# A change to a kernel

A Trainium2 kernel in raw Bass. Each change is traced through the code before it is run; then its result is given, and at the end why.

## The inputs

From the reference program:

~~~python
D_MODEL = 1024
BATCH = 1
SEQ = 256
DEPTH = 2
N_META = 16
Q_BLOCK = 128
ROPE_THETA = 500000.0
RMS_EPS = 1e-6
MLA_HEADS = 8
MLA_NOPE = 64
MLA_ROPE = 32
MLA_V = 64
MLA_Q_RANK = 384
MLA_KV_RANK = 256
DIFF_HEADS = 4
DIFF_DH = 64
DIFF_ROPE = DIFF_DH // 4
D_FF = -(-(8 * D_MODEL) // (3 * 256)) * 256
COL_Q_LAT = MLA_Q_RANK
COL_KV_LAT = MLA_KV_RANK
COL_K_ROPE = MLA_ROPE
COL_DIFF_Q = DIFF_HEADS * 2 * DIFF_DH
COL_DIFF_K = DIFF_HEADS * 2 * DIFF_DH
COL_DIFF_V = DIFF_HEADS * 2 * DIFF_DH
COL_GATE_A = D_MODEL
COL_GATE_B = D_MODEL
IN_COLS = COL_Q_LAT + COL_KV_LAT + COL_K_ROPE + COL_DIFF_Q + COL_DIFF_K + COL_DIFF_V + COL_GATE_A + COL_GATE_B
kernel_name = "hybrid_mla_diffattn_gated_block"
_drawn_inputs = setup_inputs
def setup_inputs(seed: int = 0) -> dict:
    key = jax.random.key(seed)
    ks = jax.random.split(key, 20)
    f32 = jnp.float32
    def w(k, shape, fan_in):
        return jax.random.normal(k, shape, f32) * (fan_in ** -0.5)
    def gain(k, shape):
        return 1.0 + 0.02 * jax.random.normal(k, shape, f32)
    return {
        "x": jax.random.normal(ks[0], (BATCH, SEQ, D_MODEL), f32),
        "meta_tokens": jax.random.normal(ks[1], (N_META, D_MODEL), f32),
        "norm_mix_pre": gain(ks[2], (DEPTH, D_MODEL)),
        "norm_mix_post": gain(ks[3], (DEPTH, D_MODEL)),
        "norm_ffn_pre": gain(ks[4], (DEPTH, D_MODEL)),
        "norm_ffn_post": gain(ks[5], (DEPTH, D_MODEL)),
        "w_in": w(ks[6], (DEPTH, D_MODEL, IN_COLS), D_MODEL),
        "mla_q_norm": gain(ks[7], (DEPTH, MLA_Q_RANK)),
        "mla_kv_norm": gain(ks[8], (DEPTH, MLA_KV_RANK)),
        "mla_w_uq": w(ks[9], (DEPTH, MLA_Q_RANK, MLA_HEADS * (MLA_NOPE + MLA_ROPE)), MLA_Q_RANK),
        "mla_w_ukv": w(ks[10], (DEPTH, MLA_KV_RANK, MLA_HEADS * (MLA_NOPE + MLA_V)), MLA_KV_RANK),
        "w_o_mla": w(ks[11], (DEPTH, MLA_HEADS * MLA_V, D_MODEL), MLA_HEADS * MLA_V),
        "diff_lambda": 0.1 * jax.random.normal(ks[12], (DEPTH, 4, DIFF_DH), f32),
        "diff_subln": gain(ks[13], (DEPTH, 2 * DIFF_DH)),
        "w_o_diff": w(ks[14], (DEPTH, DIFF_HEADS * 2 * DIFF_DH, D_MODEL), DIFF_HEADS * 2 * DIFF_DH),
        "w_out": w(ks[15], (DEPTH, D_MODEL, D_MODEL), D_MODEL),
        "w_gate_up": w(ks[16], (DEPTH, D_MODEL, 2 * D_FF), D_MODEL),
        "w_down": w(ks[17], (DEPTH, D_FF, D_MODEL), D_FF),
    }
def setup_inputs(seed=0):
    import zlib
    import numpy as np
    out = dict(_drawn_inputs(seed))
    spreads = {}
    factors = {'norm_ffn_post': 3.379,
     'mla_q_norm': 8.0,
     'mla_kv_norm': 7.302,
     'diff_lambda': 8.0,
     'diff_subln': 7.788}
    for name, (base, spread) in spreads.items():
        noise = np.random.default_rng([zlib.crc32(name.encode()), seed]).standard_normal(out[name].shape)
        drawn = base * np.exp(spread * noise) if base else spread * noise
        out[name] = __import__('jax').numpy.asarray(drawn.astype(out[name].dtype))
    for name, factor in factors.items():
        out[name] = (out[name] * factor).astype(out[name].dtype)
    return out
~~~

## The kernel

This version passes the check below. Parts that the changes do not touch are left out, as marked.

~~~python
import concourse.bass as bass
from concourse import mybir
from contextlib import ExitStack
import math
import numpy as np
P = 128
D_MODEL, SEQ, DEPTH, N_META = 1024, 256, 2, 16
TOK = SEQ + N_META
MLA_HEADS, NOPE, ROPE, MLA_V = 8, 64, 32, 64
Q_RANK, KV_RANK = 384, 256
DIFF_HEADS, DIFF_DH = 4, 64
DIFF_ROPE = DIFF_DH // 4
# ... lines 13 to 19 left out
QC, KVC = Q_RANK // P, KV_RANK // P
# ... lines 21 to 26 left out
RING, RAW, AHEAD, BANKS = 8, 4, 6, 4
EXTRA = 2
HI_AHEAD = AHEAD + 1
CH = [(0, 16), (16, 144), (144, 272)]
KEYS = [(0, 128), (128, 256), (256, 272)]
B0, B1, A0, A1 = 0, 272, 272, 416
HEAD_SUMS = 448
E_COLS = A0 + 2 * P
T_A0, T_B0, T_A1, T_B1, T_B2 = 0, 128, 256, 272, 400
PT_COLS = 416
UNITS = DIFF_HEADS + MLA_HEADS
MAPS = 2 * DIFF_HEADS + MLA_HEADS
PRODUCTS = DIFF_HEADS + MLA_HEADS // 2
# ... lines 40 to 46 stand in the diff
    return (UNITS - len(MOVED)) * l + (u if u < MOVED[0] else u - len(MOVED)) + 1
def products_to(u):
    return u + 1 if u < DIFF_HEADS else DIFF_HEADS + (u - DIFF_HEADS) // 2 + 1
def ends_product(u):
    return u < DIFF_HEADS or (u - DIFF_HEADS) % 2 == 1
def token_chunks(t0):
    return [c for c in CH if c[0] >= t0]
NORMS = 7
PRE_MIX, NQ, NKV, NDIFF, POST_MIX, PRE_FFN, POST_FFN = range(NORMS)
# ... lines 56 to 58 left out
ENDS = {"lat": [1] * 6, "dq": [1] * 4, "dk": [1] * 4, "dv": [1] * 4, "uq": [2, 2, 2], "ukv": [4, 4],
        "gate": [1] * 16, "oa": [2] * 4, "ob": [2] * 4, "out": [1] * 8, "gu": [1] * (2 * FC),
# ... lines 61 to 78 left out
class Plan:
    def __init__(self):
# ... lines 81 to 83 left out
        for l in range(DEPTH):
            order = [(n, i) for n in ("lat", "dq", "dk") for i in range(len(ends_of(l, n)))] + TURNS
            order += [(n, i) for n in ("gate", "oa", "ob", "out", "gu", "down") for i in range(len(ends_of(l, n)))]
# ... lines 87 to 102 left out
        self.bank, self.before = [], []
# ... lines 104 to 129 left out
def build_trunk(nc: bass.Bass, xT, x_rows, first_weights, weights, lam_in, consts, gain_rows, out):
# ... lines 131 to 134 left out
    with ctx:
        base = -(-nc.sbuf_base // 32) * 32
        def place(at, tensors):
            made = []
            for name, shape, dt in tensors:
                size = int(np.prod(shape[1:])) * (2 if dt == bf16 else 4)
                made.append(nc.alloc_sbuf_tensor_at(name, shape, dt, offset=at))
                at += -(-size // 32) * 32
            return made, at
        (w_raw, w_hi, w_lo, x_sb, hh, hl, y, rstd_h, rstd_q, acc, sq, rc_d, rs_d, rc_q, rs_q,
         cst, identb, maskb, small, pm_room, tres), at = place(base, [
# ... lines 146 to 155 left out
        (e_second,), _ = place(base + 4 * ((RAW + 2 * RING) * SLOT + GAIN_COLS + 4 * KC * TOK + 2 * TOK), [("e_second", [P, 2, A1], f32)])
# ... lines 157 to 159 left out
        lat_tmp_at = at - 4 * 3 * TOK
# ... lines 161 to 163 left out
        att0 = at
        (q_t, dqk, v_tok, gates), at = place(att0, [
            ("q_t", [P, MLA_HEADS, TOK], f32), ("dqk_t", [P, 8, TOK], f32),
            ("v_tok", [P, 3, 1024], f32), ("gates", [P, 16, TOK], f32)])
        gates_last_at = at - 4 * TOK
        k_t = nc.alloc_sbuf_tensor_at("k_t", [P, MLA_HEADS, TOK], f32, offset=base + 4 * ((RAW + 2 * RING) * SLOT + GAIN_COLS + 3 * KC * TOK))
        lat_at = at
        (lat_hi, lat_lo), at = place(lat_at, [("lat_hi", [P, QC + KVC, TOK], f32r), ("lat_lo", [P, QC + KVC, TOK], f32r)])
        (e_t, pt, ptm), _ = place(lat_at, [("e_t", [P, 2, E_COLS], f32), ("pt", [P, 2, N_META + PT_COLS], f32), ("ptm", [P, UNITS, 16], f32)])
        assert _ <= at
        v_at = at
        (kv_t, dv_t), at = place(v_at, [("kv_t", [P, MLA_HEADS, TOK], f32), ("dv_t", [P, DIFF_HEADS, TOK], f32)])
        (am_hi, am_lo, od), _ = place(v_at, [("am_hi", [P, 4, TOK], f32r), ("am_lo", [P, 4, TOK], f32r),
                                             ("od", [P, DIFF_HEADS, TOK], f32)])
        assert _ <= at
        (b_t,), at = place(at, [("b_t", [P, 4, TOK], f32)])
        (pt_a,), _ = place(base + 4 * ((RAW + 2 * RING) * SLOT + GAIN_COLS + 4 * KC * TOK + 6 * TOK), [("pt_a", [P, 2, N_META + PT_COLS], f32)])
        (pt_b0,), _ = place(lat_at + 4 * (2 * E_COLS + 2 * (N_META + PT_COLS) + 16 * UNITS), [("pt_b0", [P, N_META + PT_COLS], f32)])
        assert _ <= lat_at + 4 * 10 * TOK
        (pt_b1,), _ = place(lat_tmp_at + 4 * TOK, [("pt_b1", [P, N_META + PT_COLS], f32)])
        moved = nc.dram_tensor("moved", (DEPTH * len(MOVED) * A1, P), f32).ap()
# ... lines 185 to 229 left out
        def sem(name):
            return ctx.enter_context(nc.semaphore(name))
        piece_in = [sem(f"piece_in{q}") for q in range(len(PIECES))]
        rows_in, row_squared = sem("rows_in"), sem("row_squared")
        piece_hi, piece_lo = sem("piece_hi"), sem("piece_lo")
        raw_in = [sem(f"raw_in{i}") for i in range(RAW)]
        x_in = [sem(f"x_in{q}") for q in range(5)]
        id_in, tables_in, mask_in, lam_loaded, out_done = (sem(n) for n in ("id_in", "tables_in", "mask_in", "lam_loaded", "out_done"))
        hi_ready, lo_ready = sem("hi_ready"), sem("lo_ready")
        pe_done, tile_free, act_free = sem("pe_done"), sem("tile_free"), sem("act_free")
        dve_step = sem("dve_step")
        warm_ready, const_ready, lam_ready, lam_exp = sem("warm_ready"), sem("const_ready"), sem("lam_ready"), sem("lam_exp")
        sq_ready, sq_added = sem("sq_ready"), sem("sq_added")
        norm_sum, norm_std, norm_rec, norm_bc, norm_ready = (sem(n) for n in ("norm_sum", "norm_std", "norm_rec", "norm_bc", "norm_ready"))
        r_ready, h_hi, h_lo = sem("r_ready"), sem("h_hi_ready"), sem("h_lo_ready")
        lat_ready_hi = sem("lat_hi_ready")
        rope_in, rope_done, kr_ready, kr_copied = sem("rope_in"), sem("rope_done"), sem("kr_ready"), sem("kr_copied")
        k_copied, q_placed = sem("k_copied"), sem("q_placed")
        v_ready, v_copied = sem("v_ready"), sem("v_copied")
        v_padded, probs_padded = sem("v_padded"), sem("probs_padded")
# ... lines 250 to 256 stand in the diff
        od_summed = sem("od_summed")
        od_squared, od_ready, od_hi_ready, od_lo_ready = sem("od_squared"), sem("od_ready"), sem("od_hi_ready"), sem("od_lo_ready")
        sig_ready, mix_ready, mix_hi, mix_lo = sem("sig_ready"), sem("mix_ready"), sem("mix_hi"), sem("mix_lo")
        gain_rows_in, r_turned, r_tok_ready = sem("gain_rows_in"), sem("r_turned"), sem("r_tok_ready")
        r_sent = sem("r_sent")
        o_done, o_summed, o_biased, o_rooted, o_scaled, o_inverse, o_ready = (
            sem(n) for n in ("o_done", "o_summed", "o_biased", "o_rooted", "o_scaled", "o_inverse", "o_ready"))
        silu_done, ff_prod, ff_hi_ready, ff_lo_ready = sem("silu_done"), sem("ff_prod"), sem("ff_hi_ready"), sem("ff_lo_ready")
# ... lines 265 to 277 left out
        def maps_of(u):
            if u < DIFF_HEADS:
                return [(4, e_t[:, u % 2, :], 0), (5, e_second[:, u % 2, :], 2)]
            return [(4 + u % 2, e_t[:, u % 2, :], 0)]
        def probs_of(u):
            if u not in MOVED:
                return pt[:, u % 2, :]
            return pt_a[:, u % 2, :] if (u - MOVED[0]) // 2 % 2 == 0 else (pt_b0, pt_b1)[u % 2][:, :]
        def moved_rows(l, u):
            return moved[(moved_to(l, u) - 1) * A1:moved_to(l, u) * A1, :]
        def T0(l):
            return 0 if l < DEPTH - 1 else N_META
        def boundary_from(b):
            return N_META if b >= 2 * DEPTH - 1 else 0
        @block.sync
        def _(sp):
            def load(n, width, i=None, per=0):
                m = n if i is None else n + per * i
                if n >= FIRST + RAW:
                    sp.wait_ge(lo_ready, m - RAW + 1)
                src = weights[bass.ds(m * P, P), 0:width] if i is not None else weights[m * P:(m + 1) * P, 0:width]
                sp.dma_start(w_raw[:, n % RAW, 0:width], src).then_inc(raw_in[n % RAW], 16)
            for i, (a, b) in enumerate(PIECES):
                if a in (0, 1, 2, 4, 6):
                    q = X_OF[a]
                    xs = slice(GAIN_COLS + a * TOK if a else 0, GAIN_COLS + X_PARTS[q][1] * TOK)
                    sp.dma_start(x_sb[:, xs], xT[:, xs]).then_inc(x_in[q], 16)
                if i >= 2:
                    ws = slice(FIRST * P * a, FIRST * P * b)
                    sp.dma_start(w_first[:, ws], first_weights[:, ws]).then_inc(piece_in[i], 16)
# ... lines 308 to 310 left out
            sp.dma_start(x_tok[:, 1:3, :], x_rows[:, D_MODEL:].rearrange("p (c d) -> p c d", c=2)).then_inc(rows_in, 16)
            sp.dma_start(x_tok[0:N_META, 0, :], x_rows[0:N_META, 0:D_MODEL]).then_inc(rows_in, 16)
            load(7, SLOT)
            sp.dma_start(cst[:, 0:P], consts[:, 0:P]).then_inc(id_in, 16)
            sp.dma_start(cst[:, P:], consts[:, 512:C_ALL]).then_inc(tables_in, 16)
            sp.dma_start(stage, consts[:, P:512 + P].rearrange("p (a b) -> p a b", a=2)[:, :, 0:256]).then_inc(mask_in, 16)
            sp.dma_start(lam_raw, lam_in).then_inc(lam_loaded, 16)
            first = FIRST + RAW
            for l in range(DEPTH):
                d0 = plan.slot[l, "down", 0]
                end = d0 if l < DEPTH - 1 else plan.slots
                def send_probs(u):
                    sp.wait_ge(probs_turned, moved_to(l, u))
                    to = moved_rows(l, u).rearrange("(b k) q -> k b q", k=32)
                    for g in range(4):
                        sp.dma_start(to[:, :, 32 * g:32 * g + 32], e_second[32 * g:32 * g + 32, u % 2, :].rearrange("p (b q) -> p b q", q=32)).then_inc(probs_sent, 16)
                def fetch_probs(u):
                    if u == MOVED[0]:
# ... lines 329 to 340 stand in the diff
                    for j in range(RING):
                        load(first + j, SLOT, i, RING)
                for n in range(first + whole * RING, at):
                    load(n, SLOT)
# ... lines 345 to 351 stand in the diff
                    for j in range(RING):
                        load(first + j, SLOT, i, RING)
                for n in range(first + whole * RING, end):
                    load(n, SLOT)
                if l < DEPTH - 1:
                    with sp.Fori(0, KC // 2) as i:
                        for j in range(RING):
                            load(d0 + j, DOWN_SPLIT[j % 4] * P, i, RING)
                    first = d0 + 4 * KC
            sp.wait_ge(pe_done, plan.tile_done[plan.tile[DEPTH - 1, "out", KC - 1]])
            sp.dma_start(gain_bc[:, :], gain_rows).then_inc(gain_rows_in, 16)
            for c in range(2):
                for n in range(2):
                    cols = slice(n * HALF, (n + 1) * HALF)
                    sp.wait_ge(o_ready, 2 * c + n + 1)
                    sp.dma_start(out[c * P:(c + 1) * P, cols], o_tok[:, c, cols]).then_inc(out_done, 16)
            sp.wait_ge(out_done, 16 * 4)
        @block.scalar
        def _(act):
            def split(n, i=None, per=0):
                if n >= plan.slots:
                    return
                u, v = (0, 0) if i is None else (per * i, 4 * per * i)
                act.wait_ge(raw_in[n % RAW], 16 * (n // RAW) + v)
                if n >= RING:
                    act.wait_ge(pe_done, plan.slot_done[n - RING] + u)
                if i is None and n in key_rotary_slots:
                    raw, pair = key_rotary_weights(n)
                    act.activation(pair[:, :, 0:ROPE], raw, ACT.Copy).then_inc(hi_ready, 1)
                    return
                act.activation(w_hi[:, n % RING, :], w_raw[:, n % RAW, :], ACT.Copy).then_inc(hi_ready, 1)
# ... lines 383 to 401 left out
            def latent_eps(K):
                act.wait_ge(norm_std, K + 1)
                act.activation(eps_h, std[K % 2][:, 0:len(CH)], ACT.Square, scale=math.sqrt(EPS)).then_inc(eps_ready, 1)
            def latent(l, i):
                c0 = T0(l) if i < QC else 0
                t, K = plan.tile[l, "lat", i], NORMS * l + (NQ if i < QC else NKV)
# ... lines 408 to 414 stand in the diff
            def root(K, bank, width, t0, heads=1, col=0):
                act.wait_ge(norm_sum, K)
                if K >= 2:
                    act.wait_ge(norm_rec, K - 1)
                n = heads * len(token_chunks(t0))
                act.activation(std[K % 2][:, 0:n], ps[bank][:, col:col + n], ACT.Sqrt, bias=eps, scale=1.0 / width).then_inc(norm_std, 1)
# ... lines 421 to 469 left out
            for l in range(DEPTH):
# ... lines 471 to 473 left out
                for i in range(6):
                    if l or i:
                        split(S("lat") + i + HI_AHEAD)
# ... lines 477 to 484 left out
                for i in range(4):
                    split(S("dq") + i + HI_AHEAD)
# ... lines 487 to 490 left out
                for n in range(S("dq") + 4, S("dk") + 4):
                    split(n + HI_AHEAD)
                for st, i in TURNS:
                    split(S(st, i) + HI_AHEAD)
# ... lines 495 to 514 left out
                def exps(u):
                    if u - 2 in MOVED:
                        act.wait_ge(probs_turned, moved_to(l, u - 2))
                    for m, (bank, e, s) in enumerate(maps_of(u)):
                        act.wait_ge(negmax_ready, MAPS * l + first_map(u) + m + 1)
                        for part, (a, b) in enumerate(((B0, B1), (A0, A1))):
                            scale = DIFF_SCALE if u < DIFF_HEADS else pscale[:, part:part + 1]
                            last = act.activation(e[:, a:b], ps[bank][:, a:b], ACT.Exp, bias=mx[u % 2][:, s + part:s + part + 1],
                                                  scale=scale, accum_out=sm[u % 2][:, s + part:s + part + 1])
                        last.then_inc(exp_ready, 1)
                def hi_out(u):
                    if not ends_product(u):
                        return
                    act.wait_ge(pv_ready, PRODUCTS * l + products_to(u))
                    if u < DIFF_HEADS:
# ... lines 530 to 535 stand in the diff
                    act.wait_ge(pt_ready, turned_to(l, u))
                    b = u % 2
                    act.activation(pt[:, b, N_META:], ps[6][:, 0:PT_COLS], ACT.Copy).then_inc(pt_copied, 1)
                for i in range(16):
                    u = i - 4
                    if u < 0:
                        split(S("gate") + i + HI_AHEAD)
# ... lines 543 to 551 left out
                        elif l == 0:
                            act.wait_ge(meta_shift, 1)
                            act.activation(pm[:, 1, 0:128], pm[:, 0, 0:128], ACT.Exp, scale=pscale[0:16, 2:3])
                            act.activation(pm[:, 1, 128:256], pm[:, 0, 128:256], ACT.Exp, scale=DIFF_SCALE).then_inc(meta_exp, 1)
                        continue
                    exps(u)
                    if u >= 1:
# ... lines 559 to 567 stand in the diff
                        act.activation(ptm[0:16, :, :], ps[7][0:16, 256:256 + 16 * UNITS].rearrange("p (a b) -> p a b", a=UNITS), ACT.Copy).then_inc(meta_copied, 1)
                    if u == UNITS - 1:
                        act.activation(idle_act, eps, ACT.Sqrt)
                    if u == 5:
                        act.wait_ge(out_copied, PRODUCTS * l + DIFF_HEADS)
                        w = TOK - t0
                        act.activation(od_sq[:, 0:DIFF_HEADS * w].rearrange("p (a b) -> p a b", a=DIFF_HEADS), od[:, :, t0:], ACT.Square).then_inc(od_squared, 1)
                hi_out(MOVED[-1])
                pt_evac(UNITS - 1)
# ... lines 577 to 593 stand in the diff
                    if m < KC - 1:
                        emptied(act, t)
                        square(K, m, y[:, m, t0:], t0)
                    else:
                        act.wait_ge(pe_done, plan.tile_done[t])
                        square(K, m, ps[bank_of(t)][:, t0:TOK], t0)
                def mix_split(m):
                    act.wait_ge(mix_ready, KC * l + m + 1)
                    act.activation(hh[:, m, t0:], gates[:, 8 + m, t0:], ACT.Copy).then_inc(mix_hi, 1)
                split(S("ob") + HI_AHEAD)
                for i in range(4):
                    if i < 3:
                        split(S("ob") + i + 1 + HI_AHEAD)
                    mix_split(2 * i)
                    mix_split(2 * i + 1)
                for m in range(KC):
                    split(S("out") + m + HI_AHEAD)
# ... lines 611 to 614 left out
                def pair(j, i=None, first=False):
# ... lines 616 to 620 left out
                    split(s + HI_AHEAD, i, per)
# ... lines 622 to 627 left out
                    split(s + 1 + HI_AHEAD, i, per)
# ... lines 629 to 641 left out
                if l < DEPTH - 1:
                    for m in range(KC):
                        for j in range(4):
                            split(SD + 4 * m + j + HI_AHEAD)
# ... lines 646 to 650 left out
            for k in range(FC):
                split(SD + k + HI_AHEAD)
# ... lines 653 to 655 left out
                elif 6 <= k < 14:
                    b = k - 6
                    act.wait_ge(r_sent, 16 * 4)
                    rows = r_tok[32 * (b % 4):32 * (b % 4) + 32, b // 4, :].rearrange("p (m j) -> p m j", j=32)
                    act.dma_start(rows, tokens[b]).then_inc(r_tok_ready, 16)
# ... lines 661 to 670 left out
        def _(pool):
# ... lines 672 to 692 left out
            for l in range(DEPTH):
# ... lines 694 to 715 left out
                for p in (probs_of(MOVED[0]), probs_of(MOVED[1]), pt_b0, pt_b1):
                    ins = pool.memset(p[:, N_META + T_A1:].rearrange("p (c q) -> p c q", q=16)[:, ::(T_B2 - T_A1) // 16, :], 0.0)
                ins.then_inc(edges_padded, 1)
                if l == 0:
                    for u in range(UNITS):
                        if u - (2 if u not in MOVED else 4) in (0, 1, 4, 5):
                            pool.wait_ge(pv_ready, products_to(u - (2 if u not in MOVED else 4)))
                        if u >= UNITS - 2:
                            pool.wait_ge(pv_ready, DIFF_HEADS)
                        pool.tensor_copy(probs_of(u)[:, 0:N_META], ptm[:, u, :]).then_inc(meta_placed, 1)
# ... lines 726 to 729 left out
                for m in range(KC):
                    emptied(pool, plan.tile[l, "ob", m])
# ... lines 732 to 752 left out
        def _(dve):
# ... lines 754 to 760 left out
            def split(n, i=None, per=0):
                if n >= plan.slots:
                    return
                u = 0 if i is None else per * i
                dve.wait_ge(hi_ready, n + 1 + u)
                if i is None and n in key_rotary_slots:
                    raw, pair = key_rotary_weights(n)
                    dve.tensor_tensor(pair[:, :, ROPE:], raw, pair[:, :, 0:ROPE].bitcast(f32), ALU.subtract).then_inc(lo_ready, 1)
                    return
                dve.tensor_tensor(w_lo[:, n % RING, :], w_raw[:, n % RAW, :], w_hi[:, n % RING, :].bitcast(f32),
                                  ALU.subtract).then_inc(lo_ready, 1)
# ... lines 772 to 780 left out
            def evac(t, dst, factor, rows=slice(0, P), t0=0):
                dve.wait_ge(pe_done, plan.tile_done[t])
                dve.tensor_tensor(dst, ps[bank_of(t)][rows, t0:TOK], factor, ALU.mult).then_inc(tile_free, 1)
# ... lines 784 to 871 left out
            for l in range(DEPTH):
# ... lines 873 to 881 left out
                if l:
                    for i in range(5):
                        split(S("lat") + i + AHEAD)
# ... lines 885 to 892 left out
                split(S("lat") + (5 if l else 3) + AHEAD)
# ... lines 894 to 912 left out
                for st, base_c in (("dq", 0), ("dk", 4)):
# ... lines 914 to 917 left out
                    for i in range(4):
                        if l or st == "dk":
                            split(S(st) + i + AHEAD)
# ... lines 921 to 938 left out
                for st, i in TURNS:
                    if st != "ukv":
                        split(S(st, i) + AHEAD)
# ... lines 942 to 947 left out
                    elif st == "ukv":
                        for h in range(4 * i, 4 * i + 4):
                            evac(TL("ukv", h), kv_t[:, h, :], rstd_kv[:, :])
                            if h == 4 * i:
                                split(S(st, i) + AHEAD)
                    elif i == 0:
# ... lines 954 to 960 left out
                def negmax(u):
                    U = UNITS * l + u
                    if U >= 2:
                        dve.wait_ge(probs_ready, U - 1)
                    for m, (bank, _, s) in enumerate(maps_of(u)):
                        dve.wait_ge(scores_ready, MAPS * l + first_map(u) + m + 1)
                        dve.reduce_max(mx[u % 2][:, s:s + 1], ps[bank][:, B0:B1], AX.X)
                        v = step(dve.reduce_max(mx[u % 2][:, s + 1:s + 2], ps[bank][:, A0:A1], AX.X))
# ... lines 969 to 973 left out
                def probs(u):
# ... lines 975 to 979 left out
                    after(v)
                    v = step(dve.tensor_scalar(e[:, B0:B1], e[:, B0:B1], s[:, 0:1], None, ALU.mult))
                    ins = dve.tensor_scalar(e[:, A0:A1], e[:, A0:A1], s[:, 1:2], None, ALU.mult)
                    if u >= DIFF_HEADS:
                        ins.then_inc(probs_ready, 1)
                        if u in MOVED:
# ... lines 986 to 992 stand in the diff
                    dve.wait_ge(exp_ready, M + 2)
                    v = step(dve.reciprocal(s[:, 2:4], s[:, 2:4]))
                    after(v)
                    v = step(dve.tensor_scalar(s[:, 2:4], s[:, 2:4], neglam[:, l:l + 1], None, ALU.mult))
                    after(v)
                    for part, (a, b), done in ((1, (A0, A1), probs_first), (0, (B0, B1), probs_ready)):
                        dve.scalar_tensor_tensor(out=e[:, a:b], in0=e_second[:, u % 2, a:b], scalar=s[:, 2 + part:3 + part],
                                                 in1=e[:, a:b], op0=ALU.mult, op1=ALU.add).then_inc(done, 1)
                def out_part(u):
                    if u >= DIFF_HEADS and ends_product(u):
                        k = (u - DIFF_HEADS) // 2
                        dve.wait_ge(out_hi, MLA_HEADS // 2 * l + k + 1)
                        dve.tensor_tensor(am_lo[:, k, t0:], ps[7][:, t0:TOK], am_hi[:, k, t0:].bitcast(f32),
                                          ALU.subtract).then_inc(out_copied, 1)
                for i in range(16):
                    u = i - 4
                    if u < 0:
                        split(S("gate") + i + AHEAD)
# ... lines 1011 to 1029 left out
                            after(v)
                            dve.tensor_tensor(pm[:, 2, 128:192], pm[:, 2, 128:192], pm[:, 2, 192:256], ALU.add).then_inc(meta_probs, 1)
                        if i == 3:
                            negmax(0)
                        gate(i)
                        continue
                    if u:
# ... lines 1037 to 1049 stand in the diff
                dve.reciprocal(head_rec[:, 0:n], head_std[:, 0:n]).then_inc(norm_rec, 1)
                dve.wait_ge(norm_rec, K + 1)
# ... lines 1052 to 1057 stand in the diff
                    evac(TL("oa") + m, gates[:, m, t0:], gates[:, m, t0:], t0=t0)
                    if m in (4, 5):
                        for d in (2 * m - 8, 2 * m - 7):
# ... lines 1061 to 1068 stand in the diff
                    dve.tensor_tensor(hl[:, m, t0:], gates[:, 8 + m, t0:], hh[:, m, t0:].bitcast(f32), ALU.subtract).then_inc(mix_lo, 1)
# ... lines 1070 to 1077 stand in the diff
                mix_low(KC - 2)
                mix_low(KC - 1)
                def to_y(K, t, m):
                    if m < KC - 1:
                        dve.wait_ge(pe_done, plan.tile_done[t])
                    else:
                        dve.wait_ge(sq_ready, plan.sq0[K] + m + 1)
                    dve.tensor_copy(y[:, m, t0:], ps[bank_of(t)][:, t0:TOK]).then_inc(tile_free, 1)
                for m in range(KC):
                    split(S("out") + m + AHEAD)
# ... lines 1088 to 1091 left out
                split(S("gu") + AHEAD)
# ... lines 1093 to 1095 left out
                def pair(j, i=None, first=False):
# ... lines 1097 to 1100 left out
                    if not first:
                        split(s + AHEAD, i, RING)
                    for k, buf in ((0, gbuf), (1, ubuf)):
# ... lines 1104 to 1107 left out
                        if k == 0:
                            split(s + 1 + AHEAD, i, RING)
                    if not first:
                        lo_ff(j - 1, i)
                    if l == DEPTH - 1 and i is None and j >= 2:
                        for c in (2 * j - 4, 2 * j - 3):
                            dve.transpose(turned[:, c::KC, :], r[:, c, N_META:].rearrange("p (b i) -> p b i", i=32)).then_inc(r_turned, 1)
# ... lines 1115 to 1128 left out
                if l < DEPTH - 1:
                    for m in range(KC):
                        for j in range(4):
                            split(S("down") + 4 * m + j + AHEAD)
# ... lines 1133 to 1136 left out
            for k in range(FC):
                split(S("down") + k + AHEAD)
# ... lines 1139 to 1155 left out
        def _(pe):
            def slot_ready(n, i=None):
                pe.wait_ge(lo_ready, n + 1 + (0 if i is None else RING * i))
            def bank_free(t, i=None, per=0):
                if i is not None:
                    emptied(pe, t - BANKS, per * i)
                elif plan.before[t] is not None:
                    emptied(pe, plan.before[t])
            def block(t, n, at, width, hi, lo, t0, first, last, ahead=0):
                dst = ps[bank_of(t + ahead)][0:width, t0:TOK]
                wh, wl = (w[:, n % RING, at:at + width] for w in (w_hi, w_lo))
# ... lines 1167 to 1169 left out
            def tile(t, n, at, width, src, t0, i=None, per=0, inside=None):
                bank_free(t, i, per)
                for k, (a, b) in enumerate(src):
                    if inside and k in inside:
                        inside[k]()
                    mm = block(t, n, at + k * width, width, a, b, t0, k == 0, k == len(src) - 1, ahead=0 if i is None else per)
# ... lines 1176 to 1220 left out
            def key_rotary_tile(t, n, src):
                bank_free(t)
                pe.matmul(ps[bank_of(t)][0:2 * ROPE, 0:TOK], w_hi[:, n % RING, 0:2 * ROPE], src[0][0], start=True, stop=False)
                for k, (x_hi, x_lo) in enumerate(src):
                    at = 2 * ROPE * k
                    pe.matmul(ps[bank_of(t)][0:ROPE, 0:TOK], w_hi[:, n % RING, at:at + ROPE], x_lo, start=False, stop=False)
                    if k:
                        mm = pe.matmul(ps[bank_of(t)][0:2 * ROPE, 0:TOK], w_hi[:, n % RING, at:at + 2 * ROPE], x_hi, start=False, stop=k == KC - 1)
# ... lines 1229 to 1271 left out
            for l in range(DEPTH):
# ... lines 1273 to 1304 left out
                for st, i in TURNS:
# ... lines 1306 to 1309 left out
                    elif st == "uq":
# ... lines 1311 to 1351 left out
                def meta_transposes():
                    pe.wait_ge(meta_probs, 1)
                    for u in range(UNITS):
# ... lines 1355 to 1358 left out
                def scores(u):
                    U = UNITS * l + u
# ... lines 1361 to 1363 left out
                    for bank, (q_b, k) in zip(banks, qk(u, 144, 272)):
                        pe.matmul(bank[:, B0:B1], q_b, k, start=True, stop=False)
                    for bank, (q_a, k) in zip(banks, qk(u, 16, 144)):
                        pe.matmul(bank[:, A0:A1], q_a, k[:, 0:144], start=False, stop=False)
# ... lines 1368 to 1377 left out
                def transposes(u):
                    if u < DIFF_HEADS:
                        pe.wait_ge(probs_first, DIFF_HEADS * l + u + 1)
                    else:
                        pe.wait_ge(probs_ready, UNITS * l + u + 1)
                    if u == 0:
                        pe.wait_ge(probs_padded, l + 1)
                    else:
                        pe.wait_ge(pt_copied, turned_to(l, u) - 1)
                    e = maps_of(u)[0][1]
                    for end, src in ((T_A1 + 16, A0 + P), (T_A0 + P, A0), (T_B2 + 16, B0 + 2 * P), (T_B0 + P, B0), (T_B1 + P, B0 + P)):
                        if u < DIFF_HEADS and end == T_B2 + 16:
                            pe.wait_ge(probs_ready, UNITS * l + u + 1)
                        mm = pe.transpose(ps[6][:, end - P:end], e[:, src:src + P], ident)
# ... lines 1392 to 1398 stand in the diff
                        pe.wait_ge(out_copied, PRODUCTS * l + products_to(u) - 1)
                    if l == 0:
                        pe.wait_ge(meta_placed, u + 1)
                    if u < DIFF_HEADS:
                        parts = [(u, 0, P, P * u)]
                    else:
                        col = P * (DIFF_HEADS + (u - DIFF_HEADS) // 2)
                        parts = [(u - 1, 0, MLA_V, col), (u, MLA_V, P, col + MLA_V)]
                    first_at = 0 if l == 0 else N_META
                    for unit, a, b, col in parts:
                        pe.matmul(ps[7][a:b, first_at:TOK], v_tok[:, 0, col:col + b - a], probs_of(unit)[:, first_at:N_META + T_A1], start=True, stop=False)
                    for unit, a, b, col in parts:
                        pe.matmul(ps[7][a:b, 128:TOK], v_tok[:, 1, col:col + b - a], probs_of(unit)[:, N_META + T_A1:N_META + T_B2], start=False, stop=False)
                    for unit, a, b, col in parts:
                        mm = pe.matmul(ps[7][a:b, 256:TOK], v_tok[:, 2, col:col + b - a], probs_of(unit)[:, N_META + T_B2:], start=False, stop=True)
                    mm.then_inc(pv_ready, 1)
                for i in range(16):
# ... lines 1416 to 1418 left out
                        inside = {4: first_scores}
                    elif u == 0 and l == 0:
                        inside = {2: meta_transposes}
                    slot_ready(S("gate") + i)
                    tile(TL("gate") + i, S("gate") + i, 0, P, late, t0, inside=inside)
                    if u >= 0:
                        if u < UNITS - 1:
# ... lines 1426 to 1433 stand in the diff
                            transposes(u)
                    elif i < 3:
                        v_transposes(i)
                        if i == 2:
                            keys_ready()
                            if l == 0:
                                pe.wait_ge(const_ready, 2)
                                meta_rows()
                def first_output_tiles(src):
                    def chunk(m, k):
                        mm = block(TL("oa") + m, S("oa") + m // 2, (m % 2 * 4 + k) * P, P, *src[k], t0, k == 0, k == 3)
                        if k == 3:
                            mm.then_inc(pe_done, 1)
                    def heads_ready(k):
                        pe.wait_ge(out_copied, PRODUCTS * l + DIFF_HEADS + k + 1)
# ... lines 1449 to 1466 stand in the diff
                    bank_free(TL(st) + 1)
                    for k in range(4):
                        chunk_ready(k)
                        for m in range(2):
                            mm = block(TL(st) + m, S(st), (m * 4 + k) * P, P, *src[k], t0, k == 0, k == 3)
                            if k == 3:
# ... lines 1473 to 1475 left out
                for m in range(3, KC):
                    if m % 2 == 0:
                        slot_ready(S("oa") + m // 2)
                    tile(TL("oa") + m, S("oa") + m // 2, (m % 2) * 4 * P, P, src, t0)
                src = [(od_hi[:, k, t0:], od_lo[:, k, t0:]) for k in range(4)]
                two_half_tiles("ob", src, lambda k: pe.wait_ge(od_lo_ready, DIFF_HEADS * l + k + 1))
                for m in range(2, KC):
                    if m % 2 == 0:
                        slot_ready(S("ob") + m // 2)
                    tile(TL("ob") + m, S("ob") + m // 2, (m % 2) * 4 * P, P, src, t0)
# ... lines 1486 to 1517 left out
            def part(k, c, n):
                at, n0 = N_META + P * c, (d0 + k) % RING
                x_hi, x_lo = ff_hi[:, k, at:at + P], ff_lo[:, k, at:at + P]
# ... lines 1521 to 1546 left out
def rope_table(rot, rows, period):
# ... lines 1548 to 1552 left out
    for p0 in range(rows, P, period):
# ... lines 1554 to 1567 left out
def pack_weights(w_in, w_uq, w_ukv, w_oa, w_ob, w_out, w_gu, w_down):
# ... lines 1569 to 1573 left out
    def put(n, parts):
        at = 0
        for a in parts:
            packed[n, :, at:at + a.shape[1]] = a
            at += a.shape[1]
    for l in range(DEPTH):
        S = lambda name, i=0: plan.slot[l, name, i]
# ... lines 1581 to 1590 left out
        for h in range(MLA_HEADS):
            at = (h % 4) * KVC * P
            packed[S("ukv", h // 4), :, at:at + KVC * P] = blocks(w_ukv[l], 0, KVC, h * P, P)
        for i in range(16):
            put(S("gate") + i, [blocks(w_in[l], 0, KC, O_G + i * P, P)])
        for i in range(4):
            put(S("oa") + i, [blocks(w_oa[l], 0, 4, (2 * i + q) * P, P) for q in range(2)])
            put(S("ob") + i, [blocks(w_ob[l], 0, 4, (2 * i + q) * P, P) for q in range(2)])
# ... lines 1599 to 1642 left out
~~~

## The check

Each version is built for the chip and then run in the instruction-level simulator with its race detector on. The run must end, and the outputs must be finite and agree with the reference within bounds. A version can fail by a data race, a semaphore race, a deadlock, NaN or inf, wrong values, a read of memory that it has not written, or a refusal by the build. The simulator fills memory that was never written with NaN and refuses most reads of bytes that still belong to an earlier tile.

## Change 1, to the kernel above

~~~diff
--- before.py
+++ after.py
@@ -40,7 +40,8 @@
 def first_map(u):
     return 2 * u if u < DIFF_HEADS else u + DIFF_HEADS
 MOVED = range(DIFF_HEADS, UNITS - 2)
-MOVES = 4
+SENDS = 4
+FETCHES = 2
 def moved_to(l, u):
     return len(MOVED) * l + u - MOVED[0] + 1
 def turned_to(l, u):
@@ -250,7 +251,8 @@
         meta_half, meta_scores, meta_shift, meta_exp = (sem(n) for n in ("meta_half", "meta_scores", "meta_shift", "meta_exp"))
         meta_probs, meta_pt, meta_copied, meta_placed = sem("meta_probs"), sem("meta_pt"), sem("meta_copied"), sem("meta_placed")
         probs_first = sem("probs_first")
-        probs_turned, probs_sent, probs_landed, edges_padded = sem("probs_turned"), sem("probs_sent"), sem("probs_landed"), sem("edges_padded")
+        (probs_turned, probs_sent, probs_landed, edges_landed, edges_padded) = (
+            sem(n) for n in ("probs_turned", "probs_sent", "probs_landed", "edges_landed", "edges_padded"))
         scores_ready, negmax_ready, exp_ready, probs_ready = (sem(n) for n in ("scores_ready", "negmax_ready", "exp_ready", "probs_ready"))
         pt_ready, pt_copied, pv_ready, out_hi, out_copied = (sem(n) for n in ("pt_ready", "pt_copied", "pv_ready", "out_hi", "out_copied"))
         eps_ready = sem("eps_ready")
@@ -329,12 +331,12 @@
                         sp.wait_ge(edges_padded, l + 1)
                     if u >= MOVED[0] + 4:
                         sp.wait_ge(pv_ready, PRODUCTS * l + products_to(u - 4))
-                    sp.wait_ge(probs_sent, 16 * MOVES * moved_to(l, u))
+                    if moved_to(l, u) > 1:
+                        sp.wait_ge(probs_landed, 16 * FETCHES * (moved_to(l, u) - 1))
+                    sp.wait_ge(probs_sent, 16 * SENDS * moved_to(l, u))
                     p, rows = probs_of(u), moved_rows(l, u)
                     sp.dma_start(p[:, N_META + T_B0:].rearrange("p (c q) -> p c q", c=2)[:, :, 0:P], rows[B0:B0 + 2 * P, :].rearrange("(c k) q -> k c q", c=2)).then_inc(probs_landed, 16)
                     sp.dma_start(p[:, N_META + T_A0:N_META + T_A0 + P], rows[A0:A0 + P, :]).then_inc(probs_landed, 16)
-                    for at, row in ((T_A1, A0 + P), (T_B2, B0 + 2 * P)):
-                        sp.dma_start(p[0:16, N_META + at:N_META + at + 16], rows[row:row + 16, P - 16:]).then_inc(probs_landed, 16)
                 at = plan.slot[l, "gate", 14] + MOVED[0]
                 whole = (at - first) // RING
                 with sp.Fori(0, whole) as i:
@@ -345,7 +347,9 @@
                 for u in MOVED:
                     load(at + u - MOVED[0], SLOT)
                     send_probs(u)
-                    fetch_probs(u)
+                    if u > MOVED[0]:
+                        fetch_probs(u - 1)
+                fetch_probs(MOVED[-1])
                 first = at + len(MOVED)
                 whole = (end - first) // RING
                 with sp.Fori(0, whole) as i:
@@ -408,7 +412,7 @@
                 act.wait_ge(pe_done, plan.tile_done[t])
                 if l and i == 0:
                     act.wait_ge(pt_ready, turned_to(0, UNITS - 1))
-                    act.wait_ge(probs_landed, 16 * MOVES * moved_to(0, MOVED[-1]))
+                    act.wait_ge(probs_landed, 16 * FETCHES * moved_to(0, MOVED[-1]))
                 square(K, i if i < QC else i - QC, ps[bank_of(t)][:, c0:TOK], c0)
                 act.activation(lat_hi[:, i, c0:], ps[bank_of(t)][:, c0:TOK], ACT.Copy,
                                scale=gain[:, l, G_Q + i:G_Q + i + 1]).then_inc(lat_ready_hi, 1)
@@ -530,6 +534,16 @@
                         act.activation(od[:, u, t0:], ps[7][:, t0:TOK], ACT.Copy).then_inc(out_copied, 1)
                         return
                     act.activation(am_hi[:, (u - DIFF_HEADS) // 2, t0:], ps[7][:, t0:TOK], ACT.Copy).then_inc(out_hi, 1)
+                def fetch_edges(u):
+                    if u == MOVED[0]:
+                        act.wait_ge(edges_padded, l + 1)
+                    if u >= MOVED[0] + 4:
+                        act.wait_ge(pv_ready, PRODUCTS * l + products_to(u - 4))
+                    if moved_to(l, u) > 1:
+                        act.wait_ge(edges_landed, 16 * 2 * (moved_to(l, u) - 1))
+                    act.wait_ge(probs_sent, 16 * SENDS * moved_to(l, u))
+                    for at, row in ((T_A1, A0 + P), (T_B2, B0 + 2 * P)):
+                        act.dma_start(probs_of(u)[0:16, N_META + at:N_META + at + 16], moved_rows(l, u)[row:row + 16, P - 16:]).then_inc(edges_landed, 16)
                 def pt_evac(u):
                     if u in MOVED:
                         return
@@ -559,9 +573,11 @@
                         pt_evac(u - 1)
                     if 2 <= u < DIFF_HEADS + 2:
                         hi_out(u - 2)
-                    elif u - 3 in MOVED:
-                        hi_out(u - 3)
+                    elif u - 4 in MOVED:
+                        hi_out(u - 4)
                     split(S("gate") + i + HI_AHEAD)
+                    if u - 2 in MOVED:
+                        fetch_edges(u - 2)
                     if u == 0 and l == 0:
                         act.wait_ge(meta_pt, 1)
                         act.wait_ge(probs_padded, 1)
@@ -577,17 +593,24 @@
                 act.wait_ge(norm_sum, K0 + NDIFF)
                 n = head_blocks(l)
                 act.activation(head_std[:, 0:n], ps[6][:, HEAD_SUMS:HEAD_SUMS + n], ACT.Sqrt, bias=eps, scale=1.0 / (2 * DIFF_DH)).then_inc(norm_std, 1)
+                split(S("oa") + HI_AHEAD)
                 hi_out(UNITS - 1)
-                for q in range(4):
+                def sigmoids(q):
                     emptied(act, TL("gate") + 4 * q + 3)
                     act.activation(gates[:, 4 * q:4 * q + 4, t0:], gates[:, 4 * q:4 * q + 4, t0:], ACT.Sigmoid).then_inc(sig_ready, 1)
-                    if q % 2:
-                        split(S("oa") + q // 2 + HI_AHEAD)
-                for i in range(2, 4):
-                    split(S("oa") + i + HI_AHEAD)
-                    for d in range(2 * i - 4, 2 * i - 2):
+                def heads_hi(a, b):
+                    for d in range(a, b):
                         act.wait_ge(od_ready, DIFF_HEADS * l + d + 1)
                         act.activation(od_hi[:, d, t0:], od[:, d, t0:], ACT.Copy, scale=gsub[:, l:l + 1]).then_inc(od_hi_ready, 1)
+                sigmoids(0)
+                split(S("oa") + 1 + HI_AHEAD)
+                sigmoids(1)
+                heads_hi(0, 2)
+                split(S("oa") + 2 + HI_AHEAD)
+                heads_hi(2, 4)
+                sigmoids(2)
+                split(S("oa") + 3 + HI_AHEAD)
+                sigmoids(3)
                 def square_tile(K, t, m):
                     if m == KC - 2:
                         act.activation(idle_act, eps, ACT.Sqrt)
@@ -986,7 +1009,7 @@
                             after(v)
                             dve.wait_ge(probs_ready, UNITS * l + u + 1)
                             if u - 2 in MOVED:
-                                dve.wait_ge(probs_sent, 16 * MOVES * moved_to(l, u - 2))
+                                dve.wait_ge(probs_sent, 16 * SENDS * moved_to(l, u - 2))
                             dve.transpose(e_second[:, u % 2, :], e[:, 0:A1]).then_inc(probs_turned, 1)
                         return
                     step(ins)
@@ -1037,13 +1060,14 @@
                         negmax(u)
                     split(S("gate") + i + AHEAD)
                     probs(u)
-                    if u - 3 in MOVED:
-                        out_part(u - 3)
+                    if u - 4 in MOVED:
+                        out_part(u - 4)
                     gate(i)
                     if u == 6:
                         n = head_blocks(l)
                         dve.wait_ge(od_squared, l + 1)
                         dve.tensor_reduce(head_part[:, 0:n], od_sq[:, 0:32 * n].rearrange("p (b j) -> p b j", j=32), AX.X, ALU.add, apply_transpose=True).then_inc(od_summed, 1)
+                split(S("oa") + AHEAD)
                 K = K0 + NDIFF
                 n = head_blocks(l)
                 dve.wait_ge(norm_std, K + 1)
@@ -1052,6 +1076,7 @@
                 dve.transpose(head_rstd[:, 0:32 * n].rearrange("p (b j) -> p b j", j=32), head_rec[:, 0:n, None].to_broadcast([P, n, 32])).then_inc(norm_bc, 1)
                 out_part(MOVED[-1])
                 out_part(UNITS - 1)
+                split(S("oa") + 1 + AHEAD)
                 for m in range(KC):
                     if m % 4 == 0:
                         dve.wait_ge(sig_ready, 4 * l + m // 4 + 1)
@@ -1061,8 +1086,8 @@
                             dve.wait_ge(od_hi_ready, DIFF_HEADS * l + d + 1)
                             dve.scalar_tensor_tensor(out=od_lo[:, d, t0:], in0=od[:, d, t0:], scalar=gsub[:, l:l + 1],
                                                      in1=od_hi[:, d, t0:].bitcast(f32), op0=ALU.mult, op1=ALU.subtract).then_inc(od_lo_ready, 1)
-                    if m % 2:
-                        split(S("oa") + m // 2 + AHEAD)
+                    if m in (2, 5, 7):
+                        split(S("oa") + {2: 2, 5: 3, 7: 4}[m] + AHEAD)
                 dve.memset(idle, 0.0).then_inc(norm_ready, 1)
                 def mix_low(m):
                     dve.wait_ge(mix_hi, KC * l + m + 1)
@@ -1070,8 +1095,8 @@
                 for m in range(KC):
                     if m % 4 == 0:
                         dve.wait_ge(sig_ready, 4 * l + m // 4 + 3)
-                    if m % 2 == 0:
-                        split(S("ob") + m // 2 + AHEAD)
+                    if m in (0, 2, 4):
+                        split(S("ob") + m // 2 + 1 + AHEAD)
                     evac(TL("ob") + m, gates[:, 8 + m, t0:], gates[:, 8 + m, t0:], t0=t0)
                     if m >= 2:
                         mix_low(m - 2)
@@ -1392,7 +1417,8 @@
                     mm.then_inc(pt_ready, 1)
                 def pv(u):
                     if u in MOVED:
-                        pe.wait_ge(probs_landed, 16 * MOVES * moved_to(l, u))
+                        pe.wait_ge(probs_landed, 16 * FETCHES * moved_to(l, u))
+                        pe.wait_ge(edges_landed, 16 * 2 * moved_to(l, u))
                     else:
                         pe.wait_ge(pt_copied, turned_to(l, u))
                     if l or u:
@@ -1426,8 +1452,8 @@
                             scores(u + 1)
                         if 0 < u <= DIFF_HEADS:
                             pv(u - 1)
-                        elif u - 2 in MOVED and ends_product(u - 2):
-                            pv(u - 2)
+                        elif u - 3 in MOVED and ends_product(u - 3):
+                            pv(u - 3)
                         if u == UNITS - 2:
                             head_sums()
                         if u not in MOVED:
@@ -1449,18 +1475,20 @@
                     slot_ready(S("oa"))
                     bank_free(TL("oa"))
                     bank_free(TL("oa") + 1)
-                    for k in range(3):
+                    for k in range(2):
                         heads_ready(k)
                         for m in range(2):
                             chunk(m, k)
-                    pv(UNITS - 1)
+                    pv(MOVED[-1])
                     slot_ready(S("oa") + 1)
                     bank_free(TL("oa") + 2)
-                    for k in range(3):
+                    for k in range(2):
                         chunk(2, k)
-                    heads_ready(3)
-                    for m in range(3):
-                        chunk(m, 3)
+                    pv(UNITS - 1)
+                    for k in range(2, 4):
+                        heads_ready(k)
+                        for m in range(3):
+                            chunk(m, k)
                 def two_half_tiles(st, src, chunk_ready):
                     slot_ready(S(st))
                     bank_free(TL(st))
~~~

### Trace

1. Hunks in order.
- Constants: `MOVES` becomes `SENDS = 4`, `FETCHES = 2`.
- A new semaphore `edges_landed`.
- SP `fetch_probs`: a guard on `probs_landed`, the new `probs_sent` product, and the two edge DMAs removed.
- SP loop: `fetch_probs(u - 1)` after `send_probs(u)`, with the last fetch after the loop.
- ACT `latent`: a new count on `probs_landed`.
- ACT: `fetch_edges`, called for u-2; `hi_out` at u-4.
- ACT tail: splits, sigmoids and `od_hi` reordered.
- DVE: `SENDS` count, `out_part(u - 4)`, splits moved.
- PE: `pv` waits on both landed semaphores, runs at u-3, and `first_output_tiles` is reordered.

2. Constants and shapes. MOVED is 4..9 (UNITS = 12), and `moved_to(0,u)` runs 1..6. The main fetch views columns from T_B0 = 128 to 416 as two blocks of 144 and takes 128 of each, giving 128..255 and 272..399. The A fetch writes 0..127. The edges write 256..271 and 400..415. The two engines' writes are therefore disjoint. Each unit adds 32 to `probs_landed` and 32 to `edges_landed`, which match `16 * FETCHES` and `16 * 2`.

3. Do the edges overtake the pads? Pool zeroes those columns before `edges_padded`. ACT's `fetch_edges(4)` waits `edges_padded, l + 1`, and later edges follow in ACT's program order. For reuse of pt_a by units 8 and 9, `pv_ready >= products_to(4) = 5` is waited on both engines. That closes the buffer reuse. The DMAs touch SBUF and DRAM only and are plain copies issued from SP and ACT, so they are legal operands.

4. PE order. `pv(5)` runs at u=8 and `pv(7)` at u=10; `pv(9)` and `pv(11)` run in `first_output_tiles`. `pv(9)` waits `out_copied >= 8l+6`, met by `out_part(7)` at DVE u=11, after ACT's `hi_out(7)` at u=11. `pv(11)` waits 8l+7, met by `out_part(9)` after ACT's `hi_out(MOVED[-1])`. `heads_ready(2)` and `heads_ready(3)` then ask for 8l+7 and 8l+8. No circle appears: ACT runs `fetch_edges(9)` at u=11, before `hi_out(9)`.

5. Can SP starve the splits? With g = S("gate"), SP iteration u loads g+14+u, which waits for DVE's split of g+10+u; DVE makes that split at iteration u, before `probs(u)`. ACT at u=11 needs g+22, loaded at SP u=8. `fetch_probs(8)` at SP u=9 wants `pv_ready` 5, produced by `pv(5)` at PE u=8, whose edges come from ACT u=7. This advances.

6. Tail splits. ACT still splits oa+7, oa+8, oa+9, oa+10, then `S("ob") + HI_AHEAD` = oa+11, in order. DVE splits oa+6, oa+7, oa+8, oa+9, oa+10, then oa+11..oa+13 at ob m = 0, 2, 4, then oa+14. None is missing or duplicated. DVE's oa+6 uses ACT's split at i=15, and oa+7 follows ACT's split before `hi_out(11)`. ACT's oa+8 reuses slot oa, finished when tiles 0 and 1 get head 3, which needs only `out_part(11)`. ACT's oa+9 needs tiles 2 and 3, which need no later ACT work. DVE m=5 waits for `od_hi` 2 and 3, which ACT makes before `sigmoids(2)`. ob m=4 wants oa+13, after tiles ob2 and ob3, whose banks were freed by the oa6 and oa7 evacuations. The producer of `od_ready` is in left-out lines; the order around it shows no visible circle.

7. Now `probs_sent`. Before the change, SP ran send(4), then `wait_ge(probs_sent, 64)`, then send(5): all earlier increments were collected before the next group was issued. After it, the order is:
- u=4: load, send(4): four DMAs, 64 in all, no fetch.
- u=5: load, `probs_turned >= 2`, send(5): four more, then `fetch_probs(4)` waits `probs_sent >= 64`.

Is send(4) complete before send(5) is issued? SP itself has no `probs_sent` wait between them. `probs_turned` 2 comes from DVE's unit 5, whose guard `if u - 2 in MOVED` is false since 3 is not moved. The load's wait is on `lo_ready`. ACT's first look at `probs_sent` is `fetch_edges(4)` at u=6. Nothing printed orders the two groups.

8. Consequence. With up to 128 increments outstanding, a value of 64 can come from part of send(4) and part of send(5). The DMA engines page of the Trainium skill says completion is not FIFO per issuing engine, and that two in-flight DMAs sharing a semaphore can pass an intermediate wait early. Three waits share this: SP's `fetch_probs(4)`, ACT's `fetch_edges(4)` and DVE's `16 * SENDS * moved_to(l, u - 2)` at u=6. The first could read `moved` rows not yet written; DVE could overwrite `e_second` while send(4) still reads it.

9. Does it heal for later units? At u=6, send(6) waits `probs_turned` 3, and DVE's unit 6 waited for only 64. Send(5) may still be in flight when send(6) goes out, and DVE's unit 7 then waits 128 with 192 possible. So the pattern repeats through u=9 for ACT's and DVE's waits. Only `fetch_probs(9)`, waiting for the full 384 in layer 0, is exact.

10. Compare the landed semaphores. `fetch_probs` now waits `probs_landed >= 32 * (moved_to - 1)` before adding more, and `fetch_edges` does likewise with `edges_landed`. At fetch(5) the value must be 32, so at most 64 can exist when PE asks for 64. Those two are exact. The sends received no such guard although they now overlap.

11. A doubt to weigh: the earlier `probs_landed` was also unguarded, since fetch(6) did not wait for fetch(5). But send(6) stood behind fetch(5) on the same queue and was waited on first. That arrangement passed. Sends 4 and 5 have no wait of any kind between them, so that arrangement does not cover them.

12. Weighing. Buffers, slots, banks and the reordered tail hold up. The fault the lines leave open is the shared `probs_sent` count: at the first moved pair, the wait for 64 can be met by increments of send(5). It may be harmless in timing, if each send lands within one unit, and a detector that takes a queue as ordered would accept it. The forecast is a semaphore race, with a data race on `moved` or `e_second` as its consequence, and a pass as the main alternative.

Verdict before the run: it fails with a semaphore race (chance of passing: 36 in 100).

### Result

The version failed with a semaphore race.

~~~text
SemaphoreRace: SP (I-243) waits for semaphore $165 probs_sent >= 64, which can be met by SP (I-230) (incremented it to 16), SP (I-231) (incremented it to 32), SP (I-232) (incremented it to 48), SP (I-233) (incremented it to 64) and also by SP (I-237) (incremented it to 80), SP (I-238) (incremented it to 96), SP (I-239) (incremented it to 112), SP (I-240) (incremented it to 128): on hardware the wait may pass after either.
~~~

## Trying a fix

Step 7 found this fault. In the message, I-230 to I-233 are send(4), I-237 to I-240 send(5), and I-243 waits in `fetch_probs(4)`. A guard in `send_probs` before each group also covers the ACT and DVE waits of step 8.

~~~diff
--- before.py
+++ after.py
@@ -323,4 +323,6 @@
                 end = d0 if l < DEPTH - 1 else plan.slots
                 def send_probs(u):
+                    if moved_to(l, u) > 1:
+                        sp.wait_ge(probs_sent, 16 * SENDS * (moved_to(l, u) - 1))
                     sp.wait_ge(probs_turned, moved_to(l, u))
                     to = moved_rows(l, u).rearrange("(b k) q -> k b q", k=32)
~~~

Before send(5) SP now requires 64, before send(6) 128, and so on, so each group's increments come after those that any wait on SP, ACT or DVE counts. The new wait needs only stores that SP has already issued, so it closes no circle, and fetches stay one unit behind their sends. The remaining risk is a second fault in the reordered tail or in left-out buffer reuse, which the early stop would have hidden. Chance of passing: 82 in 100.

The patched version passed the check.

The patched version passes, which confirms that waiting for each send group before issuing the next cures the shared count on SP, ACT and DVE; it was not run on a chip. The patch gives up the overlap of two consecutive send groups. The fetch behind the next unit's send, ACT's edge fetches and the reordered tail stay. The forecast's second fault did not appear in this check.

## Why change 1 failed

The deciding rule is in the message and on the DMA page of the Trainium skill: two in-flight DMAs sharing a semaphore can pass an intermediate wait early, with stale data seen on trn2. In the passing kernel `fetch_probs(u)` stood directly after `send_probs(u)`, so its full-count wait came before the next sends. A chip could fetch unwritten rows of `moved`, or let DVE overwrite `e_second` too soon (not run).

The trace in hindsight. The forecast was right. Step 7 decided it: it showed that no printed wait completes send(4) before send(5) is issued. Step 8 then gave the mixed count of 64.

Two phrases are too strong. Step 9 says that "Only `fetch_probs(9)`" is exact in layer 0, but ACT's `fetch_edges(9)` also waits for the full 384, and SP's `fetch_probs(5)` to `fetch_probs(8)` first wait for the previous fetch, which was issued behind the counted sends on SP's queue and the same DMA engines. Step 11 says that sends 4 and 5 have no wait of any kind between them, but the load's wait on `lo_ready` and `probs_turned >= 2` stand there, as step 7 lists; neither completes send(4). Neither slip touches the forecast.

The result settles step 12's doubt: sharing SP's queue did not make the checker accept the two send groups as ordered. Step 10's view that the landed counts are exact fits the patched version, which leaves them alone and passes. Its reason is false, though: SP can issue `fetch_probs(6)` before PE in `pv(5)` asks for 64, so more than 64 can exist at that wait. The count is sound because `fetch_probs(6)` first waits for those 64, so its increments come after the ones that PE counts. Step 6 leaned on left-out lines for the producer of `od_ready`. Step 11's account of why the older `probs_landed` passed is a guess.

To carry over. When a wait on a DMA semaphore is moved behind the next group's issue, count every increment that may be outstanding at that wait. If the total can exceed the awaited value, the increments that the wait does not count must be ordered after the wait or after the increments that it counts, for example by a wait that completes the earlier group before the later one is issued.
